# A change to a kernel

A Trainium2 kernel in raw Bass. Each change is traced through the code before it is run; then its result is given, and at the end why.

## The inputs

From the reference program:

~~~python
D_MODEL = 1024
BATCH = 1
SEQ = 512
DEPTH = 2
N_A = DEPTH // 2
N_B = DEPTH - N_A
RET_HEADS = 4
RET_QK_DIM = D_MODEL // RET_HEADS
RET_V_DIM = 2 * RET_QK_DIM
RET_V_TOTAL = RET_HEADS * RET_V_DIM
RET_CHUNK = 128
A_IN_WIDTH = 2 * D_MODEL + 2 * RET_V_TOTAL
SWA_HEAD_DIM = 64
SWA_Q_HEADS = D_MODEL // SWA_HEAD_DIM
SWA_KV_HEADS = SWA_Q_HEADS // 8
SWA_GROUP = SWA_Q_HEADS // SWA_KV_HEADS
SWA_Q_WIDTH = SWA_Q_HEADS * SWA_HEAD_DIM
KV_WIDTH = SWA_KV_HEADS * SWA_HEAD_DIM
WINDOW = 128
BLOCK = 128
REL_BUCKETS = 32
REL_MAX_DIST = 128
EPS = 1e-6
DEPTH_2 = 1
D_MIX = D_MODEL
MLA_HEADS = 4
MLA_NOPE = 128
MLA_ROPE = 64
MLA_QK = MLA_NOPE + MLA_ROPE
MLA_V = 128
MLA_Q_LORA = 384
MLA_KV_LORA = 256
DIFF_HEADS = 4
DIFF_DQK = 64
DIFF_DV = 2 * DIFF_DQK
IN_MLA = MLA_Q_LORA + MLA_KV_LORA + MLA_ROPE
IN_DIFF_Q = DIFF_HEADS * 2 * DIFF_DQK
IN_DIFF_V = DIFF_HEADS * DIFF_DV
IN_COLS = IN_MLA + 2 * IN_DIFF_Q + IN_DIFF_V
ROPE_THETA = 10000.0
Q_BLOCK = 128
RMS_EPS = 1e-6
def setup_inputs(seed=0):
    out = dict(first_inputs(seed))
    for name, value in second_inputs(seed + 1).items():
        if name != "x":
            out[name + "_2"] = value
    return out
def setup_inputs(seed=0):
    import zlib
    import numpy as np
    out = dict(_drawn_inputs(seed))
    spreads = {}
    factors = {'kv_norm_g': 8.0,
     'k_norm_g': 8.0,
     'b_norm_g': 8.0,
     'b_q_norm_g': 8.0,
     'b_sinks': 6.701,
     'ada_b_2': 4.533,
     'norm1_g_2': 8.0,
     'mla_q_lat_g_2': 22.472,
     'mla_w_q_up_2': 5.953,
     'mla_kv_lat_g_2': 24.598,
     'mla_w_kv_up_2': 3.583,
     'mla_q_g_2': 25.12,
     'mla_k_g_2': 8.0,
     'diff_q_g_2': 64.0,
     'diff_k_g_2': 64.0,
     'diff_lq1_2': 64.0,
     'diff_lk1_2': 64.0,
     'diff_lq2_2': 200.0,
     'diff_lk2_2': 8.0,
     'diff_subln_g_2': 200.0,
     'norm2_g_2': 8.0,
     'peer_w_q_2': 3.006,
     'peer_sub_keys_2': 3.026,
     'peer_u_2': 3.343,
     'peer_v_2': 3.0}
    for name, (base, spread) in spreads.items():
        noise = np.random.default_rng([zlib.crc32(name.encode()), seed]).standard_normal(out[name].shape)
        drawn = base * np.exp(spread * noise) if base else spread * noise
        out[name] = __import__('jax').numpy.asarray(drawn.astype(out[name].dtype))
    for name, factor in factors.items():
        out[name] = (out[name] * factor).astype(out[name].dtype)
    return out
~~~

## The kernel

This version passes the check below. Parts that the changes do not touch are left out, as marked.

~~~python
from collections import namedtuple
from contextlib import ExitStack
import numpy as np
import concourse.bass as bass
from concourse import mybir
F32 = mybir.dt.float32
U32 = mybir.dt.uint32
F32R = mybir.dt.float32r
F16 = mybir.dt.float16
ALU = mybir.AluOpType
ACT = mybir.ActivationFunctionType
AX = mybir.AxisListType
P = 128
T = 512
NT = T // P
D = 1024
KD = D // P
# ... lines 18 to 21 left out
SWA_H, SWA_D, SWA_KV = 16, 64, 2
# ... lines 23 to 28 left out
MLA_H, NOPE, ROPE = 4, 128, 64
# ... lines 30 to 43 left out
RSTEPS = STEPS // REGIONS
# ... lines 45 to 47 left out
GATE_SCALE = 2.0 ** 15
# ... lines 49 to 58 left out
HIGHEST = 3.0e38
# ... lines 60 to 68 left out
for _name, _n in (("a_g", KD), ("kv_g", KD), ("b_g", KD), ("n1_g", KD), ("n2_g", KD), ("c", KD),
# ... lines 70 to 81 left out
ADA_IN_A = 8
# ... lines 83 to 109 left out
def plan_jobs():
# ... lines 111 to 114 left out
    for n in range(12):
        for i in range(4):
            jobs.add("a_in", n, i)
        if ADA_LAG <= n < ADA_IN_A + ADA_LAG:
# ... lines 119 to 128 left out
    jobs.add("ada", ADA_IN_A)
    for half in range(2):
        for t in range(NT):
            jobs.add("a_out", half, t)
        for n in (1,) if half == 0 else (2, 3):
            jobs.add("ada", ADA_IN_A + n)
    for k in range(KD):
        jobs.add("xT_b", k)
    for t in range(NT):
        jobs.add("kv", t)
# ... lines 139 to 261 left out
def network(nc, ins, out):
# ... lines 263 to 282 left out
    for n in range(1, 12):
        pieces += mixed(a_in[n], ada_w[n - ADA_LAG]) if ADA_LAG <= n < ADA_IN_A + ADA_LAG else a_in[n]
    for n in range(4):
        pieces += mixed(cut(("a_out", n), ins["a_w_out"][n], BANK, 2, "split", ("a_out", n // 2, NT - 1) if n % 2 else None),
                        ada_w[ADA_IN_A + n])
    pieces += cut(("kv", 0), ins["w_kv"], 256, 4, "plain", ("kv", NT - 1))
# ... lines 289 to 306 left out
    counted = {piece.name: n + 1 for n, piece in enumerate([x for x in splits if x.last is None])}
    with ExitStack() as ctx:
# ... lines 309 to 312 left out
        def sem(name):
            return ctx.enter_context(nc.semaphore(name))
# ... lines 315 to 342 left out
        ps = ctx.enter_context(nc.psum_tensor("ps", [P, NB, BANK], F32))
# ... lines 344 to 357 left out
        def col(name, k=0, n=1):
            at = COLS[name][0] + k
            return cols[:, at:at + n]
# ... lines 361 to 368 left out
        o_hi = {"a_out": parts("o_hi_a", "work", 0, RET_K, T), "b_out": parts("o_hi_b", "work", 12288, KD, T),
                "c_out": parts("o_hi_c", "work", 0, KD, T)}
        o_lo = {"a_out": parts("o_lo_a", "work", 8192, RET_K, T), "b_out": parts("o_lo_b", "work", 16384, KD, T),
# ... lines 372 to 382 left out
        b_kvT, b_qT, b_xn, b_qn = W(0, KD, T), W(0, KD, T), W(16384, NT, D), W(8192, NT, D)
# ... lines 384 to 429 left out
        e_sum = kept[7][:, 0:GATHERED * PEER_H].rearrange("p (h u) -> p h u", u=GATHERED)
        e_inv = kept[7][:, 16:16 + GATHERED * PEER_H].rearrange("p (h u) -> p h u", u=GATHERED)
        r_y = [tables[:, 0:D], hT[:, 0:4, 0:GATHERED * P]]
        LateRanking = namedtuple("LateRanking", "rank eq sums sel")
        def late_places(place):
            def Y(at, *dims):
                n = int(np.prod(dims))
                v = place[:, at:at + n]
                return v.rearrange("p (a b) -> p a b", b=dims[-1]) if len(dims) == 2 else \
                    v.rearrange("p (a b c) -> p a b c", b=dims[1], c=dims[2]) if len(dims) == 3 else v
            n, k = GATHERED, GATHERED * TOPK
            return LateRanking(
                rank=Ranking(
                    scr=Y(0, 2 * n, NKEYS), cand=Y(512, n, SUMS), cscr=Y(784, n, SUMS), eq=None,
                    v=Y(1056, 2, n, TOPK), idxf=Y(1120, 2, n, TOPK), idx=Y(1184, 2, n, TOPK).bitcast(U32),
                    pos=Y(1248, 3, k).bitcast(U32), posf=Y(1344, 2, k), past=Y(1408, k)),
                eq=[Y(0, k, TOPK), Y(512, k, TOPK)], sums=Y(1440, n, TOPK), sel=Y(1472, 2, n, TOPK))
        late = [late_places(W(14336, 2048))] + [late_places(ring[:, 10240:12288])] * (PEER_H - 1)
        d_h2 = tables[:, 2048:4096].rearrange("p (t d) -> p t d", d=D)
        grid = W(0, RSTEPS, RSTEPS, PAIR * BATCH).rearrange("p x y (j t) -> p x y j t", t=BATCH)
        u_ring, v_ring = W(16384, 2, PAIR, KD, P), W(20480, 2, PAIR, D)
        twins = lambda v: v.bitcast(F16).rearrange("p (g n t) -> p g n t", g=BATCH // TWIN, t=TWIN)
        wide_iota = consts[:, 0:NKEYS * TWIN // 2].bitcast(F16).rearrange("p (i t) -> p i t", t=TWIN)
        hot_i = [twins(ring[:, 8192 + b * 1024:8192 + (b + 1) * 1024]) for b in range(2)]
        hot_j = [[twins(v) for v in vs] for vs in ((ysum[:, 0:256], ysum[:, 256:512]), (spare[:, 0:256], spare[:, 256:512]))]
        g_rest = spare[:, 0:DT]
        experts = [W(8192 + r * 2 * D, 2 * D) for r in range(4)] + \
                  [ring[:, r * 2 * D:(r + 1) * 2 * D] for r in (2, 3, 0, 1)]
        quarters = lambda v: v.rearrange("p (a b) -> p a b", b=GATHERED * P)
        row_v = [[v[:, D:2 * D] for v in experts], [quarters(v[:, D:2 * D]) for v in experts]]
        bank_full = [sem(f"bank_full{b}") for b in range(NB)]
        bank_free = [sem(f"bank_free{b}") for b in range(NB)]
        piece_loaded = [sem(f"piece_loaded{s}") for s in range(NPIECE)]
        w_high = sem("w_high")
# ... lines 464 to 469 stand in the diff
        x_loaded = [sem(f"x_loaded{t}") for t in range(NT)]
        const_loaded = sem("const_loaded")
        ret_loaded = sem("ret_loaded")
        row_loaded = sem("row_loaded")
        gate_bias = sem("gate_bias")
        bias_kept = sem("bias_kept")
        bias_loaded = sem("bias_loaded")
        made = sem("made")
        sq_done = sem("sq_done")
        ms_done = sem("ms_done")
        rr_done = sem("rr_done")
        xn_done = sem("xn_done")
        silu_c = sem("silu_c")
        ada_step = sem("ada_step")
        mod_done = sem("mod_done")
        qk_tmp = sem("qk_tmp")
        qk_done = sem("qk_done")
        z_sq = sem("z_sq")
        z_ms = sem("z_ms")
        z_r = sem("z_r")
        bias_done = sem("bias_done")
        k_sq = sem("k_sq")
        k_ss = sem("k_ss")
        k_ms = sem("k_ms")
        k_r = sem("k_r")
        k_n = sem("k_n")
        hn_sq = sem("hn_sq")
        hn_ss = sem("hn_ss")
        hn_ms = sem("hn_ms")
        hn_r = sem("hn_r")
        kvl_scaled = sem("kvl_scaled")
        sw_s = sem("sw_s")
        sw_m = sem("sw_m")
        sw_d = sem("sw_d")
# ... lines 504 to 557 left out
        def full(eng, *key):
            b, use = jobs(*key)
            eng.wait_ge(bank_full[b], use + 1)
            return ps[:, b, :]
# ... lines 562 to 566 left out
        def raw(*name):
            c = place[name]
            n = pieces[c].src.shape[1]
            at = c % NPIECE * PIECE
            return ring[:, at:at + n].rearrange("p (k c) -> p k c", k=pieces[c].kt)
# ... lines 572 to 578 left out
        def used(eng, piece):
            if piece.last is None:
# ... lines 581 to 587 left out
        def _(sp):
# ... lines 589 to 593 left out
            for c, piece in enumerate(pieces):
# ... lines 595 to 611 left out
                if name == ("a_out", 1, 0):
# ... lines 613 to 649 left out
        def _(pe):
            opened = [0]
            def start(*key):
                assert jobs.number[key] == opened[0], key
                opened[0] += 1
                b, use = jobs(*key)
                if use:
                    pe.wait_ge(bank_free[b], use)
                return ps[:, b, :]
            def end(mm, *key):
                mm.then_inc(bank_full[jobs(*key)[0]], 1)
            def transposes(key, src, ready=None):
                o = start(*key)
                for t in range(NT):
                    s = src(t)
                    if ready is not None:
                        ready(t)
                    mm = pe.transpose(o[0:s.shape[1], t * P:(t + 1) * P], s, ident[:])
                end(mm, *key)
            def stream_transposes(name, xn, n):
                def one(k, t):
                    mm = pe.transpose(ps[:, jobs(name, k)[0], t * P:(t + 1) * P], xn[:, t, k * P:(k + 1) * P], ident[:])
                    if t == NT - 1:
                        end(mm, name, k)
# ... lines 674 to 682 left out
            def project(keys_, names, x, tokens, width, tile_major=0, ready=[lambda k: None] * 2, order=range(4),
# ... lines 684 to 708 left out
                for name, ks in steps[:major]:
                    pe.wait_ge(w_split, split_at[name] + 1)
                    for i in range(4):
                        mm = one(i, name, ks)
                        if name == names[-1]:
                            end(mm, *keys_[i])
                    if name in counted:
                        mm.then_inc(w_used, 1)
                for i in order if tile_major else ():
                    ahead(i)
                    for name, ks in steps[major:]:
# ... lines 720 to 722 left out
                        if name == names[-1]:
                            end(mm, *keys_[i])
                        elif i == order[-1]:
                            mm.then_inc(w_used, 1)
            def tokens_by_features(key, lhsT, w, kt, c0, width, t, ready=None):
                o = start(*key)
                for k in range(kt):
                    if ready is not None and t == 0:
                        drained(pe, ready, k)
                    mm = pe.matmul(o[:, 0:width], lhsT[:, k, t * P:(t + 1) * P], w(k)[:, c0:c0 + width],
                                   start=(k == 0), stop=(k == kt - 1))
                end(mm, *key)
# ... lines 735 to 742 left out
            def ada(n):
# ... lines 744 to 753 left out
                end(mm, "ada", n)
# ... lines 755 to 758 left out
            end(pe.matmul(o[0:SWA_H, 0:384], bias_w, bias_hot, start=True, stop=True), "bias", 0)
            pe.wait_ge(made, 1)
            for n in range(12):
                project([("a_in", n, i) for i in range(4)], [("a_in", n, p) for p in range(4)],
                        (x_hi, x_lo["a"], 0), n >= RET_H, BANK,
                        ready=[lambda k: pe.wait_ge(x_high, k + 1), lambda k: drained(pe, "xT_a", k)])
                if ADA_LAG <= n < ADA_IN_A + ADA_LAG:
                    ada(n - ADA_LAG)
            for h in range(RET_H + 1):
                if h < RET_H:
                    pe.wait_ge(qk_done, 4 * (h + 1))
                    for j in range(NT):
                        o = start("ret_s", h, j)
                        for e in range(2):
                            mm = pe.matmul(o[:, 0:T - j * P], a_k[:, h, e, j * P:(j + 1) * P],
                                           a_q[:, h, e, j * P:T], start=(e == 0), stop=(e == 1))
                        end(mm, "ret_s", h, j)
                if h >= 1:
                    g = h - 1
                    for t in range(NT):
                        drained(pe, "a_in", RET_H + g, t)
                    for i in range(NT):
                        drained(pe, "ret_s", g, i)
                        o = start("ret_o", g, i)
                        for j in range(i + 1):
                            mm = pe.matmul(o, a_sT[:, g % 2, j, (i - j) * P:(i - j + 1) * P],
                                           a_v[:, j, g * BANK:(g + 1) * BANK], start=(j == 0), stop=(j == i))
                        end(mm, "ret_o", g, i)
            for f in range(RET_K):
                transposes(("zT_a", f), lambda t: a_z[:, t, f * P:(f + 1) * P],
                           lambda t: drained(pe, "ret_o", f // 4, t))
            ada(ADA_IN_A)
            output("a_out", "zT_a", 2, 0, ((ADA_IN_A + 1,), (ADA_IN_A + 2, ADA_IN_A + 3)))
            stream_transposes("xT_b", b_xn, 1)
# ... lines 793 to 799 stand in the diff
            def swa_scores(v, i):
                n, g = v // SWA_KV, v % SWA_KV
                k0, w0 = max(n - 1, 0) * P, P if n == 0 else 0
                if n == 0:
                    drained(pe, "kT", g)
                    for half in range(2):
                        drained(pe, "qT", SWA_JOBS * g + i + half)
                os = [start("swa_s", v, i + half) for half in range(2)]
                for m in range(2):
                    for half in range(2):
                        rows_ = slice(half * SWA_D, (half + 1) * SWA_D)
                        mm = pe.matmul(os[half][:, m * SWA_W + w0:(m + 1) * SWA_W],
                                       b_qT[rows_, SWA_JOBS * g + i + m, n * P:(n + 1) * P],
                                       b_kT[rows_, g, k0:(n + 1) * P], start=True, stop=True)
                        if m == 1:
                            end(mm, "swa_s", v, i + half)
            def swa_turned(v, i):
                o = start("swa_pT", v, i)
                pe.wait_ge(sw_pn, v + 1)
                for m in range(2):
                    for kt in range(1 if v < SWA_KV else 0, 2):
                        c = (2 * m + kt) * P
                        mm = pe.transpose(o[:, c:c + P], b_s[v % 4][:, 2 * i + m, kt * P:(kt + 1) * P], ident[:])
                end(mm, "swa_pT", v, i)
            def swa_output(q):
                for half in range(2):
                    o = start("swa_o", q, half)
                    for g in range(SWA_KV):
                        for i in range(2 * half, 2 * half + 2):
                            drained(pe, "swa_pT", SWA_KV * q + g, i)
                    for kt in range(1 if q == 0 else 0, 2):
                        for g in range(SWA_KV):
                            pT = b_pT[(SWA_KV * q + g) % SWA_BUFFERS]
                            mm = pe.matmul(o[g * SWA_D:(g + 1) * SWA_D, :],
# ... lines 834 to 836 left out
                    end(mm, "swa_o", q, half)
# ... lines 838 to 884 left out
            q_w = lambda k: raw("q_up", 0, k)[:, 0, :]
            kv_w = lambda k: raw("kv_up", 0, k)[:, 0, :]
            for t in range(NT):
                tokens_by_features(("q_nope", t), c_qlT, q_w, 3, 0, 512, t)
                tokens_by_features(("q_rope", t), c_qlT, q_w, 3, 512, 256, t)
# ... lines 890 to 895 left out
            for n in range(n_units + ATT_LAG):
                if n < n_units:
                    kind, h, i = att_units[n]
                    q, N = slice(i * P, (i + 1) * P), (i + 1) * P
                    if kind == "m":
# ... lines 901 to 907 left out
                        end(mm, "att_s", n, 0)
                    else:
# ... lines 910 to 912 left out
                        for c in range(2):
                            rows_ = slice(c * ROPE, (c + 1) * ROPE)
                            mm = pe.matmul(os[c][:, 0:N], c_qdT[rows_, h, q], c_kdT[rows_, h, 0:N], start=True, stop=True)
                            end(mm, "att_s", n, c)
# ... lines 917 to 921 left out
                if n < NT:
                    tokens_by_features(("k_nope", n), c_kvlT, kv_w, 2, 0, 512, n)
                    tokens_by_features(("v_up", n), c_kvlT, kv_w, 2, 512, 512, n)
# ... lines 925 to 933 left out
                if ATT_PT <= n < n_units + ATT_PT:
# ... lines 935 to 944 left out
                    end(mm, "att_pT", m)
                if n >= ATT_LAG:
# ... lines 947 to 957 left out
                    end(mm, "att_o", m)
# ... lines 959 to 964 left out
            def part_transposes(name, tiles, ready):
                for j in range(KD // 2):
# ... lines 967 to 972 left out
                    end(mm, name, j)
# ... lines 974 to 977 left out
            def query(name, piece, f, tokens, ks):
                w = raw(piece, f, 0)
# ... lines 980 to 987 left out
                if ks[-1] == KD - 1:
                    end(mm, name, f)
            def key_scores(queries, name, g, buf):
# ... lines 991 to 995 left out
                end(mm, name, g)
# ... lines 997 to 1005 left out
            for i in range(GATHERED * 2):
# ... lines 1007 to 1012 left out
                end(mm, "h2", i)
# ... lines 1014 to 1017 left out
            def table(i, src):
# ... lines 1019 to 1022 left out
                end(mm, "pairs", i)
# ... lines 1024 to 1076 left out
                if m < U_FIRST:
                    query("pqL", "pql", f, LATE, ALL[half * 4:half * 4 + 4])
                    if half == 1:
                        key_scores("pqL", "peer_l", f - 1, f - 1)
                elif m < U_FIRST + 4 * PAIR:
                    if m == U_FIRST:
                        key_scores("pqL", "peer_l", f - 1, f - 1)
                    n, j = divmod((m - U_FIRST) // 2, PAIR)
                    dense_u(n, 16, range(j, j + 1), ALL[half * 4:half * 4 + 4])
            for b in range(4):
                pe.wait_ge(bank_free[b], jobs.uses[b])
            for n in range(2):
                dense_v(n, n, 16, first=n == 0)
                dense_u(n, 32, range(0, 1))
                spread_gates(n + RSTEPS, n)
                dense_u(n, 32, range(1, PAIR))
            for q in range(REGIONS):
                with pe.Fori(q == 0, RSTEPS // 2 - (q == REGIONS - 1)) as turn:
                    for s in range(2):
                        n = turn * 2 + (q * RSTEPS + s)
                        dense_v(n, s, (turn + q * RSTEPS // 2) * 16 + 16)
                        dense_u(s, (turn + q * RSTEPS // 2) * 16 + 32, range(0, 1))
                        if q + 1 < REGIONS:
                            spread_gates(n + RSTEPS, s)
                        dense_u(s, (turn + q * RSTEPS // 2) * 16 + 32, range(1, PAIR))
            dense_v(STEPS - 2, STEPS % 2, STEPS // 2 * 16)
            last_dense_v(STEPS - 1, 1 - STEPS % 2, STEPS // 2 * 16)
        @block.vector
        def _(dve):
            def stream_norm(n, xn, t, turn=None):
                dve.wait_ge(rr_done, NT * n + (t if turn is None else turn) + 1)
                dve.tensor_scalar(xn[:, t, :], xres[:, t, :], stat[:, 2, t:t + 1], None, ALU.mult).then_inc(xn_done, 1)
            def gate_columns():
                dve.wait_ge(gate_bias, 16)
# ... lines 1111 to 1117 stand in the diff
                    for t in range(NT):
                        if half == 1 and t >= 2:
                            stream_norm(n, xn, t - 2)
                        if name == "a_out" and half == 0 and t == 0:
                            dve.wait_ge(x_again, 16 * NT)
                        o = full(dve, name, half, t)
                        x = xres[:, t, half * BANK:(half + 1) * BANK]
                        if gate is None:
                            taken(dve.tensor_tensor(x, x, o, ALU.add), name, half, t)
                        else:
                            i = half * NT + t
                            dve.tensor_tensor(tmp[:, i % 2, :], o, gate[:, half * BANK:(half + 1) * BANK],
                                              ALU.mult).then_inc(out_tmp, 1)
# ... lines 1131 to 1136 stand in the diff
                if n >= 2:
                    full(dve, "ada", n - 2)
                for k in range(KD):
                    if k % 2 == 0:
                        arrived(dve, "ada", n, k // 2)
                    w = raw("ada", n, k // 2)[:, k % 2, :]
                    if k == 0:
                        dve.tensor_scalar(y[:], w, csil[:, k:k + 1], None, ALU.mult).then_inc(ada_step, 1)
                    else:
                        dve.wait_ge(ada_step, KD * n + k)
                        dve.scalar_tensor_tensor(y[:], w, csil[:, k:k + 1], y[:],
                                                 ALU.mult, ALU.add).then_inc(ada_step, 1)
            def ada_out(n):
                part, half = ADA_ORDER[n] // 2, ADA_ORDER[n] % 2
                o = full(dve, "ada", n)
                if part in (2, 5):
                    g = gates[:, part // 3, half * BANK:(half + 1) * BANK]
                    taken(dve.tensor_tensor(g, o, g, ALU.add), "ada", n)
                else:
                    taken(dve.tensor_tensor(modcol[:, part, half * 4:half * 4 + 4], o[:, 0:4],
                                            col("ada_b", part * KD + half * 4, 4), ALU.add), "ada", n)
            for t in range(NT):
                stream_norm(0, a_xn, t)
            dve.wait_ge(const_loaded, 32)
            for k in range(KD):
                o = full(dve, "xT_a", k)
                dve.wait_ge(x_high, k + 1)
                taken(dve.scalar_tensor_tensor(x_lo["a"][:, k, :], o, col("a_g", k), x_hi[:, k, :], ALU.mult,
                                               ALU.subtract), "xT_a", k)
            o = full(dve, "bias", 0)
            dve.wait_ge(row_loaded, 16 * 7)
            dve.tensor_tensor(bias_mask, o[0:SWA_H, 0:384], bias_mask, ALU.add).then_inc(bias_done, 1)
            dve.wait_ge(bias_done, 1)
            taken(dve.tensor_scalar(bias_mask, bias_mask, float(SWA_D ** 0.5), None, ALU.mult), "bias", 0)
            dve.wait_ge(silu_c, 1)
            dve.wait_ge(ret_loaded, 32)
            for n in range(12):
# ... lines 1174 to 1184 left out
                        taken(dve.tensor_tensor(dst[:, n, 1, :], o, cos, ALU.mult), "a_in", n, 2 * i + 1)
                        taken(dve.tensor_tensor(tmp[:, 1, :], e, sin, ALU.mult), "a_in", n, 2 * i)
                        dve.wait_ge(qk_tmp, 2 * (u + 1))
                        dve.tensor_tensor(dst[:, n, 0, :], dst[:, n, 0, :], tmp[:, 0, :],
                                          ALU.subtract).then_inc(qk_done, 1)
                        drained(dve, "a_in", n, 2 * i + 1)
                        drained(dve, "a_in", n, 2 * i)
                        dve.tensor_tensor(dst[:, n, 1, :], dst[:, n, 1, :], tmp[:, 1, :],
                                          ALU.add).then_inc(qk_done, 1)
                if 1 <= n <= ADA_IN_A:
                    ada(n - 1)
                if ADA_LAG <= n < ADA_IN_A + ADA_LAG:
                    ada_out(n - ADA_LAG)
            ada(ADA_IN_A)
            for h in range(RET_H + 1):
                if h < RET_H:
                    for j in range(NT):
                        o = full(dve, "ret_s", h, j)
                        if h >= 2:
                            full(dve, "ret_o", h - 2, NT - 1)
                        taken(dve.tensor_tensor(a_sT[:, h % 2, j, 0:T - j * P], o[:, 0:T - j * P],
                                                decay[:, h, 0:T - j * P], ALU.mult), "ret_s", h, j)
                if h >= 1:
                    for i in range(NT):
                        u = (h - 1) * NT + i
                        dve.wait_ge(z_r, u + 1)
                        drained(dve, "a_in", 8 + h - 1, i)
                        o = full(dve, "ret_o", h - 1, i)
                        z = a_z[:, i, (h - 1) * BANK:h * BANK]
                        taken(dve.scalar_tensor_tensor(z, o, rstat[:, 2, u:u + 1], z, ALU.mult, ALU.mult),
                              "ret_o", h - 1, i)
            for f in range(RET_K):
                o = full(dve, "zT_a", f)
                dve.wait_ge(o_high, f + 1)
# ... lines 1219 to 1234 stand in the diff
            ksq = tmp[:, 0, :].rearrange("p (t g d) -> p t g d", g=SWA_KV, d=SWA_D)
            dve.tensor_tensor(ksq, kview, kview, ALU.mult).then_inc(k_sq, 1)
            dve.wait_ge(k_sq, 1)
            kss = astat[:, 0, 0:8].rearrange("p (t g) -> p t g", g=SWA_KV)
            dve.tensor_reduce(kss, ksq, AX.X, ALU.add).then_inc(k_ss, 1)
            dve.wait_ge(k_r, 1)
            kr = astat[:, 2, 0:8].rearrange("p (t g) -> p t g", g=SWA_KV)
            for dup in range(2):
                dve.tensor_tensor(b_kn[:, :, :, dup, :], kview,
                                  kr.unsqueeze(3).to_broadcast([P, NT, SWA_KV, SWA_D]), ALU.mult).then_inc(k_n, 1)
            def hn_reduce(n):
                key, what, at, heads, width = hn_units[n]
                b = n % 4
                sq = sqbuf(n)[:, 0:heads * width].rearrange("p (h d) -> p h d", d=width)
                dve.wait_ge(hn_sq, n + 1)
                if n >= 4:
                    dve.wait_ge(hn_r, n - 3)
                dve.tensor_reduce(hstat[:, b, 0, 0:heads], sq, AX.X, ALU.add).then_inc(hn_ss, 1)
            def hn_scale(n, dst):
                key, what, at, heads, width = hn_units[n]
                dve.wait_ge(hn_r, n + 1)
                o = full(dve, *key)
                r = hstat[:, n % 4, 2, 0:heads].unsqueeze(2).to_broadcast([P, heads, width])
                scaled = dve.tensor_tensor(dst.rearrange("p (h d) -> p h d", d=width),
                                           o[:, at:at + heads * width].rearrange("p (h d) -> p h d", d=width),
                                           r, ALU.mult)
                if what == "kvl":
                    scaled.then_inc(kvl_scaled, 1)
                else:
                    taken(scaled, *key)
            def hn_run(n0, n1, dst, after=None):
                for n in range(n0, n1 + 2):
                    if n < n1:
                        hn_reduce(n)
                    if n >= n0 + 2:
                        hn_scale(n - 2, dst(n - 2))
                        if after is not None:
# ... lines 1272 to 1276 left out
            for g in range(SWA_KV):
                o = full(dve, "kT", g)
                taken(dve.tensor_scalar(b_kT[:, g, :], o, col("k_g"), None, ALU.mult), "kT", g)
            for i in range(0, KD, 2):
                o = full(dve, "qT", i)
                taken(dve.tensor_scalar(b_qT[:, i, :], o, col("q_g"), None, ALU.mult), "qT", i)
            dve.tensor_scalar(n_sinks, row("sinks"), -1.0, None, ALU.mult).then_inc(sinks_done, 1)
            for i, (part, g) in enumerate(((1, "n1_g"), (4, "n2_g"))):
                for c in range(2):
                    drained(dve, "ada", (2 if i == 0 else 6) + c)
                dve.scalar_tensor_tensor(modcol[:, part, :], modcol[:, part, :], 1.0, col(g, 0, KD),
# ... lines 1288 to 1290 left out
            def swa_reduce(v, i):
# ... lines 1292 to 1298 left out
                for m in range(2):
                    h = 2 * i + m
                    mm = dve.tensor_tensor_reduce(
                        out=s[:, h, w0:SWA_W], in0=o[:, m * SWA_W + w0:(m + 1) * SWA_W],
                        in1=b_bias[:, 2 * SWA_JOBS * g + h, w0:SWA_W], scale=-float(SWA_D ** -0.5), scalar=HIGHEST,
# ... lines 1304 to 1367 left out
            add_residual("b_out", 2, c_xn)
# ... lines 1369 to 1379 left out
            for i in range(2):
                dve.tensor_tensor_reduce(out=ysum[:, i * ROPE:(i + 1) * ROPE], in0=row(f"lq{i + 1}"),
                                         in1=row(f"lk{i + 1}"), scale=1.0, scalar=0.0, op0=ALU.mult,
# ... lines 1383 to 1387 left out
            dve.tensor_scalar(lam[:, 6:7], col("sub_g"), 1.0 - LAMBDA_INIT, None, ALU.mult).then_inc(sub_done, 1)
# ... lines 1389 to 1443 left out
            def att_scores(n):
# ... lines 1445 to 1447 left out
                for c in range(1 if kind == "m" else 2):
# ... lines 1449 to 1455 left out
                    taken(dve.tensor_tensor_reduce(
                        out=c_s[:, sl, 0:N], in0=o[:, 0:N], in1=mask,
                        scale=-float((NOPE + ROPE) ** -0.5 if kind == "m" else ROPE ** -0.5), scalar=HIGHEST,
# ... lines 1459 to 1526 left out
            for n in range(4):
                drained(dve, "ada", ADA_IN_A + n)
# ... lines 1529 to 1755 left out
            def dot_rows(n, pair):
                h, k = n // HEAD_STEPS, n % HEAD_STEPS * STEP_K + pair
                for u in range(GATHERED):
# ... lines 1759 to 1761 left out
                    dve.tensor_tensor_reduce(out=experts[e][:, 0:D], in0=experts[e][:, 0:D], in1=d_h2[:, u, :],
                                             scale=1.0, scalar=0.0, op0=ALU.mult, op1=ALU.add,
# ... lines 1764 to 1783 left out
            def gathered_out(u, ready):
                dve.wait_ge(g_used, ready)
                y, gate = xres[:, u, :], gates[:, 1, :]
                if u == 1:
                    y, gate = quarters(y), quarters(gate)
                dve.tensor_tensor(y, r_y[u], gate, ALU.mult).then_inc(out_ready, 1)
# ... lines 1790 to 1793 left out
            def gating(n):
# ... lines 1795 to 1799 left out
                gate = grid[:, n % RSTEPS] if region % 2 == 0 else grid[:, :, n % RSTEPS]
                dve.tensor_tensor(gated, gated, gate.rearrange("p b j t -> p j b t"), ALU.mult).then_inc(dense_coef, 1)
# ... lines 1802 to 1844 left out
        def _(act):
# ... lines 1846 to 1853 left out
            def high_parts(end):
                while split_n[0] < min(end, len(splits)):
# ... lines 1856 to 1862 left out
                    act.activation(w_hi[q % NPIECE][:, 0:n], ring[:, at:at + n], ACT.Copy).then_inc(w_high, 1)
# ... lines 1864 to 1866 left out
            def stream_squares(n, xn, ready, tiles=range(NT)):
                for t in tiles:
                    ready(t)
                    act.activation(xn[:, t, :], xres[:, t, :], ACT.Square,
# ... lines 1871 to 1873 left out
            high_parts(NPIECE)
            for k in range(KD):
                o = full(act, "xT_a", k)
                act.activation(x_hi[:, k, :], o, ACT.Copy, scale=col("a_g", k)).then_inc(x_high, 1)
            act.activation(csil[:], col("c", 0, KD), ACT.Silu).then_inc(silu_c, 1)
            drained(act, "bias", 0)
            act.dma_start(ins["bias_rows"].rearrange("p h u -> h p u"),
                          bias_mask.unsqueeze(1).to_broadcast([SWA_H, P, 384])).then_inc(bias_kept, 16)
            for n in range(12):
                high_parts_for("a_in", n, 3)
                for t in range(NT) if n >= RET_H else ():
                    o = full(act, "a_in", n, t)
                    if n < 2 * RET_H:
                        taken(act.activation(a_v[:, t, (n - 4) * BANK:(n - 3) * BANK], o, ACT.Copy), "a_in", n, t)
                    else:
                        taken(act.activation(a_z[:, t, (n - 8) * BANK:(n - 7) * BANK], o, ACT.Silu), "a_in", n, t)
            high_parts(split_at["a_out", 0, 0] + NPIECE)
            for h in range(RET_H):
                for i in range(NT):
                    u = h * NT + i
                    o = full(act, "ret_o", h, i)
                    if u >= 2:
                        act.wait_ge(z_sq, u - 1)
                    elif u == 0:
                        act.wait_ge(qk_done, 16)
                    act.activation(tmp[:, u % 2, :], o, ACT.Square, accum_out=rstat[:, 0, u:u + 1]).then_inc(z_sq, 1)
            for f in range(RET_K):
                o = full(act, "zT_a", f)
                act.activation(o_hi["a_out"][:, f, :], o, ACT.Copy).then_inc(o_high, 1)
            high_parts(split_at["b_in", 0, 0] + 2)
            def from_out(name):
                def ready(t):
                    drained(act, name, 0, t)
                    drained(act, name, 1, t)
                return ready
# ... lines 1909 to 1917 stand in the diff
                drained(act, "zT_a", f)
            act.dma_start(b_bias, bass.AP(ins["bias_rows"].tensor, P - 1, [[SWA_H * 384 - 1, P], [384, SWA_H], [1, SWA_W]]))\
               .then_inc(bias_loaded, 16)
            for t in range(NT):
                o = full(act, "kv", t)
                taken(act.activation(b_kv[:, t, :], o[:, 0:256], ACT.Copy), "kv", t)
            def hn_square(n):
                key, what, at, heads, width = hn_units[n]
                o = full(act, *key)
                if what == "kpe":
                    act.wait_ge(kvl_scaled, key[2] + 1)
                if n >= 2:
                    act.wait_ge(hn_ss, n - 1)
                act.activation(sqbuf(n)[:, 0:heads * width], o[:, at:at + heads * width], ACT.Square).then_inc(hn_sq, 1)
            act.wait_ge(k_ss, 1)
            for n in range(2):
                high_parts_for("b_in", n, 3)
                for t in range(NT):
                    hn_square(n * NT + t)
            def swa_kept(v, i):
                c0 = P if v < SWA_KV else 0
                o = full(act, "swa_pT", v, i)
                if v >= SWA_BUFFERS:
                    full(act, "swa_o", (v - SWA_BUFFERS) // 2, 1)
                dst = b_pT[v % SWA_BUFFERS][:, 2 * i:2 * i + 2, :]
                src = o.rearrange("p (m c) -> p m c", m=2)
                taken(act.activation(dst[:, :, c0:SWA_W], src[:, :, c0:SWA_W], ACT.Copy), "swa_pT", v, i)
            def swa_exps(v):
                m_, d_, l_, es_ = (swa_stat(a, v) for a in range(4))
                w0 = P if v < SWA_KV else 0
                act.wait_ge(sw_m, v + 1)
                if v >= 4:
                    act.wait_ge(sw_pn, v - 3)
                for h in range(2 * SWA_JOBS):
                    s = b_s[v % 4][:, h, w0:SWA_W]
                    act.activation(s, s, ACT.Exp, scale=-1.0, bias=m_[:, h:h + 1],
# ... lines 1954 to 1959 left out
            def gated_high(q):
                for half in range(2):
                    act.wait_ge(sw_u, 2 * q + half + 1)
                    at = slice(4 * half, 4 * half + 4), slice(q * P, (q + 1) * P)
                    act.activation(o_hi["b_out"][:, at[0], at[1]], b_z[:, at[0], at[1]], ACT.Copy).then_inc(o_high, 1)
            high_parts(split_at["b_in", 3, 3])
            for t in range(NT):
                gate_silu(2, t)
                o = full(act, "qT", 2 * t + 1)
                taken(act.activation(b_qT[:, 2 * t + 1, :], o, ACT.Copy, scale=col("q_g")), "qT", 2 * t + 1)
# ... lines 1970 to 1990 left out
            for k in range(KD):
                o = full(act, "xT_c", k)
                act.activation(x_hi[:, k, :], o, ACT.Identity, scale=modcol[:, 1, k:k + 1],
# ... lines 1994 to 1997 left out
            for n, chunk in enumerate((0, 1, None, 2, 3)):
                if chunk is not None:
                    high_parts(c_ahead[chunk])
                for t in range(NT):
                    if chunk == 2 and t == 2:
                        for i in range(3):
                            o = full(act, "qlT", i)
                            taken(act.activation(c_qlT[:, i, :], o, ACT.Copy, scale=col("qlat_g", i)), "qlT", i)
                        for i in range(2):
                            o = full(act, "kvlT", i)
                            taken(act.activation(c_kvlT[:, i, :], o, ACT.Copy, scale=col("kvlat_g", i)), "kvlT", i)
                    hn_square(HN_SWA + n * NT + t)
            high_parts(split_at["c_out", 0, 0])
            for t in range(NT):
                o = full(act, "c_in", 4, t)
                taken(act.activation(c_dv[:, t, :], o, ACT.Copy), "c_in", 4, t)
            for n in range(HN_PROJ, HN_PROJ + 8):
                hn_square(n)
            for h in range(DIFF_H):
                o = full(act, "qdT", h)
                taken(act.activation(c_qdT[:, h, :], o, ACT.Copy), "qdT", h)
                o = full(act, "kdT", h)
                taken(act.activation(c_kdT[:, h, :], o, ACT.Copy), "kdT", h)
# ... lines 2021 to 2023 left out
            act.activation(c_kpeT[0], o, ACT.Copy, scale=own_rows[:, 0:1])
            taken(act.activation(c_kpeT[1], o, ACT.Copy, scale=own_rows[:, 1:2]), "kpeT", 0)
            n_units = len(att_units)
            for n in range(n_units + ATT_LAG):
                if n < n_units:
                    kind, h, i = att_units[n]
                    N = (i + 1) * P
                    for c in range(1 if kind == "m" else 2):
# ... lines 2032 to 2036 left out
                        act.activation(s, s, ACT.Exp, scale=-1.0, bias=astat[:, c, at],
                                       accum_out=astat[:, 4 + c, at]).then_inc(at_p, 1)
                if n < NT:
                    hn_square(HN_PROJ + 8 + n)
                    o = full(act, "v_up", n)
                    taken(act.activation(c_v[:, n, :], o, ACT.Copy), "v_up", n)
                for what, h in TURNED.get(n, ()):
                    o = full(act, what, h)
                    if what == "qnT":
                        taken(act.activation(c_qnT[:, h, :], o, ACT.Copy, scale=col("mq_g")), "qnT", h)
                    elif what == "knT":
                        taken(act.activation(c_knT[:, h, :], o, ACT.Copy, scale=col("mk_g")), "knT", h)
                    else:
                        taken(act.activation(c_qrT[h], o, ACT.Copy), "qrT", h)
                if n >= ATT_FIRST and n % 3 == 0:
                    high_parts(split_at["c_out", 0, 0] + min((n - ATT_FIRST) // 3 + 1, NPIECE))
                if ATT_PT <= n < n_units + ATT_PT:
# ... lines 2054 to 2059 left out
                    taken(act.activation(c_pT[:, m % 8, 0:N], o[:, 0:N], ACT.Copy), "att_pT", m)
                if n >= ATT_LAG:
                    kind, h, i = att_units[n - ATT_LAG]
                    if kind == "d":
# ... lines 2064 to 2068 left out
                        act.activation(c_sq[u % 2], c_od[i][:, h * P:(h + 1) * P], ACT.Square, scale=SQ_SCALE,
                                       accum_out=rstat[:, 0, at:at + 1]).then_inc(od_sq, 1)
            act.wait_ge(sub_done, 1)
            for k in range(KD):
                o = full(act, "mT", k)
                if k < 4:
                    act.activation(o_hi["c_out"][:, k, :], o, ACT.Copy).then_inc(o_high, 1)
                else:
                    act.activation(o_hi["c_out"][:, k, :], o, ACT.Copy, scale=lam[:, 6:7]).then_inc(o_high, 1)
            high_parts(len(splits))
            def modulate(name, j, at):
                o = full(act, name, j)
                for k in (2 * j, 2 * j + 1):
                    mm = act.activation(hT[:, k, at:at + 2 * P], o[:, k % 2 * 2 * P:(k % 2 + 1) * 2 * P], ACT.Identity,
                                        scale=modcol[:, 4, k:k + 1], bias=modcol[:, 3, k:k + 1])
# ... lines 2084 to 2094 left out
            def keep_query(name, scores, f):
# ... lines 2096 to 2098 left out
                taken(act.activation(d_qT[:, f % 4, :], o[:, 0:DT], ACT.Copy), name, f)
            def keep_late(g):
                o = full(act, "peer_l", g)
                taken(act.activation(late_s[:, g, :, :].rearrange("p t n -> p (t n)"), o[:, 0:DT], ACT.Copy), "peer_l", g)
            for f in range(2 * PEER_H + 1):
# ... lines 2104 to 2108 left out
                if f >= 1:
                    o = full(act, "peer_s", f - 1)
                    taken(act.activation(d_s[f - 1][:].rearrange("p t n -> p (t n)"), o[:, 0:DT], ACT.Copy),
                          "peer_s", f - 1)
            act.activation(wide_iota, iota[:].unsqueeze(2).to_broadcast([P, NKEYS, TWIN]), ACT.Copy)\
               .then_inc(iota_ready, 1)
            for i in range(GATHERED * 2):
                o = full(act, "h2", i)
                taken(act.activation(d_h2[:, i // 2, (i % 2) * BANK:(i % 2 + 1) * BANK], o, ACT.Copy), "h2", i)
# ... lines 2118 to 2125 left out
            def keep_gates(region, m):
# ... lines 2127 to 2129 left out
                act.activation(dst, ps[:, 6 + s, :].rearrange("p (t n j) -> p n j t", n=RSTEPS, j=PAIR), ACT.Copy,
                               scale=1.0 / GATE_SCALE).then_inc(spread_kept, 1)
# ... lines 2132 to 2170 left out
        def _(pool):
# ... lines 2172 to 2200 left out
            def low_parts(end):
                while split_n[0] < min(end, len(splits)):
# ... lines 2203 to 2211 left out
            low_parts(split_at["a_out", 0, 0] + NPIECE)
# ... lines 2213 to 2234 left out
            for n, chunk in enumerate((0, 1, None, 2, 3)):
                if chunk is not None:
# ... lines 2237 to 2306 left out
def shape_constants():
# ... lines 2308 to 2318 left out
    col = np.arange(896)[None, :] - 384
    c["causal"] = np.where(col <= np.arange(P)[:, None], 0.0, NEG).astype(f)
# ... lines 2321 to 2331 left out
def lay_out(i):
# ... lines 2333 to 2345 left out
    gate = wb[:, D:].reshape(D, SWA_H, SWA_D)[:, pairs, :].reshape(D, D)
    a["b_w_in"] = _chunks(np.concatenate([q, gate], 1), BANK)
# ... lines 2348 to 2367 left out
    col = {"a_g": i["a_norm_g"], "kv_g": i["kv_norm_g"], "b_g": i["b_norm_g"], "n1_g": i["norm1_g_2"],
# ... lines 2369 to 2371 left out
    a["cols"] = np.ascontiguousarray(np.concatenate([_colvec(np.asarray(col[n])) for n in COLS], 1))
# ... lines 2373 to 2395 left out
~~~

## The check

Each version is built for the chip and then run in the instruction-level simulator with its race detector on. The run must end, and the outputs must be finite and agree with the reference within bounds. A version can fail by a data race, a semaphore race, a deadlock, NaN or inf, wrong values, a read of memory that it has not written, or a refusal by the build. The simulator fills memory that was never written with NaN and refuses most reads of bytes that still belong to an earlier tile.

## Change 1, to the kernel above

~~~diff
--- before.py
+++ after.py
@@ -464,6 +464,8 @@
         w_split = sem("w_split")
         w_used = sem("w_used")
         x_high = sem("x_high")
+        kvT_even = sem("kvT_even")
+        kvT_odd = sem("kvT_odd")
         o_high = sem("o_high")
         x_low = sem("x_low")
         x_again = sem("x_again")
@@ -793,7 +795,13 @@
             for p in range(2):
                 arrived(pe, "kv", 0, p)
             for t in range(NT):
-                tokens_by_features(("kv", t), b_kvT, lambda k: raw("kv", 0, k // 4)[:, k % 4, :], KD, 0, 256, t, "xT_b")
+                o = start("kv", t)
+                for k in range(KD):
+                    if t == 0:
+                        pe.wait_ge((kvT_even, kvT_odd)[k % 2], k // 2 + 1)
+                    mm = pe.matmul(o[:, 0:256], b_kvT[:, k, t * P:(t + 1) * P], raw("kv", 0, k // 4)[:, k % 4, :],
+                                   start=(k == 0), stop=(k == KD - 1))
+                end(mm, "kv", t)
             def swa_input(n):
                 project([("b_in", n, t) for t in range(NT)], [("b_in", n, p) for p in range(4)],
                         (x_hi, x_lo["b"], 0), n < 2, BANK, ready=[lambda k: drained(pe, "xT_b", k)] * 2)
@@ -1111,7 +1119,7 @@
                 ada_out(ADA_IN_A)
                 ada_out(ADA_IN_A + 1)
                 ada(ADA_IN_A + 3)
-            def add_residual(name, n, xn, gate=None, between=None):
+            def add_residual(name, n, xn, gate=None, between=None, ahead_of_last=None):
                 for half in range(2):
                     if half == 1 and between is not None:
                         between()
@@ -1131,6 +1139,8 @@
                             dve.wait_ge(out_tmp, i + 1)
                             taken(dve.tensor_tensor(x, x, tmp[:, i % 2, :], ALU.add), name, half, t)
                 for t in range(NT - 2, NT):
+                    if t == NT - 1 and ahead_of_last is not None:
+                        ahead_of_last()
                     stream_norm(n, xn, t)
             def ada(n):
                 y = ada_sum[n % 2]
@@ -1219,16 +1229,24 @@
                 taken(dve.tensor_tensor(o_lo["a_out"][:, f, :], o, o_hi["a_out"][:, f, :], ALU.subtract), "zT_a", f)
             ada(ADA_IN_A + 1)
             ada(ADA_IN_A + 2)
-            add_residual("a_out", 1, b_xn, between=gate_columns)
-            for n in range(2, 4):
-                ada_out(ADA_IN_A + n)
-            for k in range(KD):
+            def last_gates():
+                for n in range(2, 4):
+                    ada_out(ADA_IN_A + n)
+            add_residual("a_out", 1, b_xn, between=gate_columns, ahead_of_last=last_gates)
+            def kv_even(k):
+                o = full(dve, "xT_b", k)
+                dve.tensor_scalar(b_kvT[:, k, :], o, col("kv_g", k), None, ALU.mult).then_inc(kvT_even, 1)
+            def b_low(k):
                 o = full(dve, "xT_b", k)
                 dve.wait_ge(x_high, KD + k + 1)
-                if k % 2 == 0:
-                    dve.tensor_scalar(b_kvT[:, k, :], o, col("kv_g", k), None, ALU.mult)
                 taken(dve.scalar_tensor_tensor(x_lo["b"][:, k, :], o, col("b_g", k), x_hi[:, k, :], ALU.mult,
                                                ALU.subtract), "xT_b", k)
+            kv_even(0)
+            b_low(0)
+            for k in range(2, KD, 2):
+                kv_even(k)
+            for k in range(1, KD):
+                b_low(k)
             for t in range(NT):
                 drained(dve, "kv", t)
             kview = b_kv[:, :, 0:P].rearrange("p t (g d) -> p t g d", d=SWA_D)
@@ -1909,9 +1927,10 @@
             stream_squares(1, b_xn, from_out("a_out"))
             for k in range(KD):
                 o = full(act, "xT_b", k)
-                if k % 2:
-                    act.activation(b_kvT[:, k, :], o, ACT.Copy, scale=col("kv_g", k))
                 act.activation(x_hi[:, k, :], o, ACT.Copy, scale=col("b_g", k)).then_inc(x_high, 1)
+                for odd in range(1, KD, 2) if k == 0 else ():
+                    o = full(act, "xT_b", odd)
+                    act.activation(b_kvT[:, odd, :], o, ACT.Copy, scale=col("kv_g", odd)).then_inc(kvT_odd, 1)
             high_parts(split_at["b_in", 0, 0] + NPIECE)
             act.wait_ge(bias_kept, 16)
             for f in range(RET_K):
~~~

### Trace

1. The diff, hunk by hunk.
 - Semaphores `kvT_even` and `kvT_odd` are created.
 - PE: `tokens_by_features(("kv", t), ..., "xT_b")` becomes an inline loop. For `t == 0` it waits on the new semaphores instead of `drained(pe, "xT_b", k)`. It reads `b_kvT` and writes the kv banks.
 - DVE: `add_residual` gains `ahead_of_last`, called before `stream_norm` of tile 3.
 - DVE: `last_gates` moves `ada_out(10)` and `ada_out(11)` into that hook. The `b_kvT`/`x_lo["b"]` loop is split into `kv_even` and `b_low` and reordered.
 - ACT: the odd `b_kvT` copies move to directly after `x_hi[0]`, each incrementing `kvT_odd`.

2. Does `last_gates` deadlock? It waits on `full(dve, "ada", 10)` and `("ada", 11)` before normalising tile 3. Job order places `ada` 10 and 11 after `a_out` half 1 and before `xT_b`, and `start` asserts this order on PE. PE's `ada(n)` needs DVE's column sums. `ada(ADA_IN_A + 2)` precedes `add_residual`, and `ada(ADA_IN_A + 3)` is in `gate_columns`, run by `between()` at half 1. PE therefore reaches both jobs without needing tile 3 of `b_xn`. No cycle appears in these lines; the body of PE's `ada` is left out.

3. Hook data: `ada_out` writes `modcol` or `gates` from PSUM and drains the ada banks. `stream_norm` reads `xres` and `stat` and writes `xn`. These are disjoint. The gate bias path in `gate_columns` still comes first. Other callers of `add_residual` get `None`. The hook fires once, at t = 3.

4. Bank arithmetic, from the printed job order and taking banks in turn over NB = 8 (the size of NB and the allocator are left out). Count from `a_out` half 0 as 0..3: ada 9 is 4, half 1 is 5..8, ada 10 and 11 are 9 and 10, `xT_b` 0..7 are 11..18, kv 0..3 are 19..22. Under that count kv t reuses the bank of `xT_b` t, and `start("kv", t)` waits for its `bank_free`, which `b_low(t)` increments. For kv 0, `b_low(0)` needs `x_high >= KD + 1`, given by ACT's first `x_hi`. For kv 1, `b_low(1)` needs ACT's `x_hi[1]`, issued after the four odd copies. All four odd copies wait only for transposes already issued on PE. No cycle arises here either.

5. Do the PE waits cover every byte of `b_kvT`? k = 0 waits even >= 1, k = 1 odd >= 1, k = 2 even >= 2, k = 6 even >= 4, k = 7 odd >= 4. `kv_even` runs for 0, then 2, 4, 6: four increments, in order, by DVE alone. ACT runs 1, 3, 5, 7: four increments by ACT alone. Every value waited for has one meaning. Tokens t = 1..3 follow on PE after all eight waits. Reads are covered.

6. Does an early write to `b_kvT` at work 0 hit `o_hi_a`, which PE read for `a_out`? Each writer first waits for `full(..., "xT_b", k)`. That transpose is behind the `a_out` matmuls on PE, where matmuls complete in program order. Closed. The later `b_qT` at the same place is written after `full("qT")`, behind the kv matmuls on PE.

7. Could a bank be freed while ACT still needs it? `bank_free` for `xT_b` k comes from `b_low(k)`, which waits for `x_high >= KD + k + 1`. For odd k, ACT issues `b_kvT[:, k]` before `x_hi[1]`, hence before `x_hi[k]`, and its queue is strict FIFO. For even k, `kv_even(k)` precedes `b_low(k)` on DVE's FIFO. Release stays sound. `project` for `b_in` still waits on `drained(pe, "xT_b", k)`, covering `x_hi` and `x_lo`.

8. Which waits left with the old loop? Before, DVE did `o = full(...)`, then `dve.wait_ge(x_high, KD + k + 1)`, and only then read the bank for `b_kvT`. ACT's read for odd `b_kvT` came before its `x_high` increment. So DVE never touched bank k until ACT had finished with it. In `kv_even` the body is only `full(dve, "xT_b", k)` and the `tensor_scalar`.

9. Trip k = 0. PE's last transpose into the bank increments `bank_full`. DVE in `kv_even(0)` waits for exactly that, then reads `ps[:, b, :]`. ACT, after `stream_squares`, waits for the same value and reads the same bank for `x_hi[:, 0, :]`. Neither waits for the other, and all 128 partitions and 512 columns are common. Is a read against a read harmless? The Trainium skill's PSUM page states that ScalarE-read with VectorE-read on one bank and quadrant raises `PSUM_COLLISION`, and that colliding readers mostly return wrong data. It is a bank conflict.

10. Middle and last trips. `kv_even(2)`, `kv_even(4)` and `kv_even(6)` follow `b_low(0)`, whose wait covers only `x_hi[0]`. ACT's `x_hi[2]`, `x_hi[4]` and `x_hi[6]` come later on ACT, each gated only by `full`. No edge leads from `kvT_even` to ACT, so these pairs are also unordered. They may miss each other in time, while k = 0 has both engines released by one event.

11. The odd banks: ACT reads both `b_kvT[k]` and `x_hi[k]`. DVE's `b_low(k)` waits for `x_high` beyond both. Ordered.

12. Does the kernel elsewhere keep two readers of a bank apart? In `hn_square`, `if what == "kpe": act.wait_ge(kvl_scaled, key[2] + 1)` holds ACT's read until DVE's read of other columns of that bank is finished. No printed data dependency calls for it; it separates the engines at a bank. This supports the reading in step 9, without being its basis.

13. Legality: `tensor_scalar` from PSUM with a `[P, 1]` scalar and the ACT copy with scale are forms used before, writing SBUF. Two more semaphores come out of the 256 on the core, of which some are reserved; the full count is left out.

14. Weighing: data arrival, counts, release and progress all hold. The unordered DVE and ACT reads of the even `xT_b` banks remain, first met at bank k = 0. Wrong values would come only through that conflict, so a PSUM bank conflict is the expected first report. The doubt is whether the detector treats two reads as a conflict.

Verdict before the run: it fails with a data race (chance of passing: 20 in 100).

### Result

The version failed with a data race.

~~~text
PsumBankConflict: PSUM bank conflict (core 0): Activation READ(ps) and the earlier DVE READ(ps) both use PSUM bank 5, partitions 0-31, and nothing orders them: the earlier instruction is DVE instruction #231 and engine Activation is only synchronized with DVE instructions through #230.
Prior Instruction I-8154 : DVE TensorScalarPtr wait:S[bank_full5]>=16 out=[dt.float32@work_set:[[24576, 128], [1, 512]]] in=[dt.float32@ps_set+2560:[[4096, 128], [1, 512]], dt.float32@cols_set+8:[[106, 128], [1, 1]]] op0=AluOpType.mult reverse0=False op1=AluOpType.bypass reverse1=False apply_transpose=False is_tensor_scalar_addr=False is_scalar_tensor_tensor=False is_tensor_tensor_scan=False negate_second_output=False  update:S[kvT_even]++1
Current Instruction I-12711 : ACT Activation wait:S[bank_full5]>=16 out=[dt.float32r@x_hi_57_set:[[4096, 128], [1, 512]]] in=[dt.float32@ps_set+2560:[[4096, 128], [1, 512]], 0, dt.float32@cols_set+16:[[106, 128], [1, 1]], 0] func=ActivationFunctionType.Copy  update:S[x_high]++1
~~~

## Trying a fix

Steps 8 to 10 found this. The prior DVE read is `kv_even(0)`, reading bank 5 with cols offset 8 and updating `kvT_even`; the current Activation read is `x_hi[:, 0, :]` with offset 16, updating `x_high`. Both wait only for `bank_full5` >= 16. Banks k = 2, 4, 6 need the same missing edge.

~~~diff
--- before.py
+++ after.py
@@ -1928,4 +1928,6 @@
             for k in range(KD):
                 o = full(act, "xT_b", k)
+                if k % 2 == 0:
+                    act.wait_ge(kvT_even, k // 2 + 1)
                 act.activation(x_hi[:, k, :], o, ACT.Copy, scale=col("b_g", k)).then_inc(x_high, 1)
                 for odd in range(1, KD, 2) if k == 0 else ():
~~~

ACT now reads each even bank only after `kv_even` of that bank, and `b_low` still waits for `x_high`, so all three reads are ordered. The early even copies stay early. `kv_even(0)` needs only `bank_full`, and `kv_even(2)` stands behind `b_low(0)`, which needs only ACT's first `x_hi`, so no cycle arises. The increments all come from DVE in order. What remains is a second fault that this early stop hid, likely in left-out lines. Chance of passing: 88 in 100.

The patched version passed the check.

The pass confirms that the ACT waits on `kvT_even` order the reads and that no second fault stood behind the first in the check; the patched version was not run on a chip. It cures the fault and keeps the early even copies. It gives up the freedom of ACT's even `x_hi` reads; the odd `b_kvT` copies, queued behind `x_hi[:, 0, :]`, now also wait for `kv_even(0)`. The waits for k = 2, 4 and 6 were not tested alone.

## Why change 1 failed

By the Trainium skill's PSUM page, two engines may not use one bank and quadrant at once, reads included. Before the change, `dve.wait_ge(x_high, KD + k + 1)` stood ahead of DVE's even `b_kvT` read and kept the engines apart. The change moved that read into `kv_even`, which waits only for `bank_full`, the same count that releases ACT's read. A chip is exposed too; whether these two reads overlap in time there was not run.

The trace in hindsight. The forecast was right. Step 8 found the lost `x_high` wait and step 9 the pair that the message reports. Steps 2 and 4 rested on left-out lines: the body of PE's `ada`, and NB with the allocator. The count of 11..18 for `xT_b` and 19..22 for kv agrees with the printed job order. Step 14's doubt, whether two reads count as a conflict, is settled by the message. The three further banks of step 10 are not named by it; the patched version covers them with `kvT_even` values 2, 3 and 4. It keeps the `kvT_even` and `kvT_odd` waits on PE and the `last_gates` hook, so the pass supports steps 2 to 5 as far as the check goes.

To carry over. When a PSUM read is moved ahead of a wait that looked needed only for another operand, check whether that wait also kept another engine's read of the same bank and quadrant apart, and, if no other chain of waits orders the two reads, add one, in either direction.
